# A change to a kernel

A Trainium2 kernel in Tile. Each change is traced through the code before it is run; then its result is given, and at the end why.

## The inputs

From the reference program:

~~~python
D_MODEL = 1024
BATCH = 1
SEQ = 256
DEPTH = 2
GRID_W = 64
CTX_LEN = 256
N_MIXERS = 2
CHUNK = 64
EPS = 1e-6
N_ADA = 6
M_HEADS = 4
M_DV = D_MODEL // M_HEADS
M_DK = M_DV // 2
M_CONV = 3
M_QK = M_HEADS * M_DK
M_V = M_HEADS * M_DV
M_PROJ = 2 * M_QK + 2 * M_V + 4 * M_HEADS
H_HEADS = 8
H_DK = 128
H_DV = D_MODEL // H_HEADS
H_K = H_HEADS * H_DK
H_V = H_HEADS * H_DV
H_PROJ = 3 * H_K + 2 * H_V
N_EXPERTS = 16
N_GROUPS = 4
E_PER_GROUP = N_EXPERTS // N_GROUPS
TOP_K = 2
D_EXPERT = 512
N_MLSTM = (DEPTH + 1) // 2
N_HGRN = DEPTH // 2
kernel_name = 'hybrid_mlstm_hgrn2_moe_dit'
_drawn_inputs = setup_inputs
def setup_inputs(seed: int = 0) -> dict:
    key = jax.random.key(seed)
    ks = iter(jax.random.split(key, 32))
    f32 = jnp.float32
    def w(shape, fan_in, scale=1.0):
        return (scale * fan_in ** -0.5) * jax.random.normal(next(ks), shape, f32)
    def gain(shape):
        return 1.0 + 0.05 * jax.random.normal(next(ks), shape, f32)
    def small(shape, s=0.02):
        return s * jax.random.normal(next(ks), shape, f32)
    forget_base = jnp.linspace(3.0, 6.0, M_HEADS, dtype=f32)
    zeros_h = jnp.zeros((M_HEADS,), f32)
    gate_base = jnp.concatenate([zeros_h, forget_base, zeros_h, forget_base])
    return {
        'x': jax.random.normal(next(ks), (BATCH, SEQ, D_MODEL), f32),
        'c': jax.random.normal(next(ks), (BATCH, D_MODEL), f32),
        'ctx': jax.random.normal(next(ks), (BATCH, CTX_LEN, D_MODEL), f32),
        'c_ctx': jax.random.normal(next(ks), (D_MODEL,), f32),
        'ada_w': w((DEPTH, D_MODEL, N_ADA * D_MODEL), D_MODEL, 0.5),
        'ada_b': small((DEPTH, N_ADA * D_MODEL)),
        'norm_mix_g': gain((DEPTH, D_MODEL)),
        'norm_ffn_g': gain((DEPTH, D_MODEL)),
        'final_g': gain((D_MODEL,)),
        'm_w_in': w((N_MLSTM, D_MODEL, M_PROJ), D_MODEL),
        'm_conv_w': w((N_MLSTM, M_CONV, 2 * M_QK), M_CONV),
        'm_conv_b': small((N_MLSTM, 2 * M_QK)),
        'm_gate_b': gate_base + small((N_MLSTM, 4 * M_HEADS), 0.1),
        'm_head_g': gain((N_MLSTM, M_V)),
        'm_w_out': w((N_MLSTM, M_V, D_MODEL), M_V),
        'h_w_in': w((N_HGRN, D_MODEL, H_PROJ), D_MODEL),
        'h_lower_bounds': small((DEPTH, 2 * H_K), 0.1),
        'h_head_g': gain((N_HGRN, H_V)),
        'h_w_out': w((N_HGRN, H_V, D_MODEL), H_V),
        'router_w': w((D_MODEL, N_EXPERTS), D_MODEL),
        'router_bias': small((N_EXPERTS,), 0.01),
        'e_w_gate': w((DEPTH, N_EXPERTS, D_MODEL, D_EXPERT), D_MODEL),
        'e_w_up': w((DEPTH, N_EXPERTS, D_MODEL, D_EXPERT), D_MODEL),
        'e_w_down': w((DEPTH, N_EXPERTS, D_EXPERT, D_MODEL), D_EXPERT),
    }
def setup_inputs(seed=0):
    import zlib
    import numpy as np
    out = dict(_drawn_inputs(seed))
    spreads = {}
    factors = {'m_conv_b': 8.0, 'm_head_g': 3.044, 'h_lower_bounds': 8.0, 'h_head_g': 2.81}
    for name, (base, spread) in spreads.items():
        noise = np.random.default_rng([zlib.crc32(name.encode()), seed]).standard_normal(out[name].shape)
        drawn = base * np.exp(spread * noise) if base else spread * noise
        out[name] = __import__('jax').numpy.asarray(drawn.astype(out[name].dtype))
    for name, factor in factors.items():
        out[name] = (out[name] * factor).astype(out[name].dtype)
    return out
~~~

## The kernel

This version passes the check below. Parts that the changes do not touch are left out, as marked.

~~~python
import math
from contextlib import ExitStack
import concourse.bass as bass
import concourse.tile as tile
from concourse import mybir
from concourse.masks import make_identity
import concourse._compat as _compat
def _warn_once_fixed(msg, *args, **kwargs):
    kwargs.pop("level", None)
_compat.warn_once_per_call_stack = _warn_once_fixed
_compat.log.warn_once_per_call_stack = _warn_once_fixed
FT = mybir.dt.float32
FR = mybir.dt.float32r
I32 = mybir.dt.int32
U32 = mybir.dt.uint32
AF = mybir.ActivationFunctionType
OP = mybir.AluOpType
AX = mybir.AxisListType
ET = mybir.EngineType
PSUM = bass.MemoryType.PSUM
DRAM = bass.MemoryType.DRAM
D = 1024
KT = 8
# ... lines 24 to 30 stand in the diff
    def __init__(self, tc, st):
        self.tc, self.nc = tc, tc.nc
        nc = self.nc
        self.const = st.enter_context(tc.tile_pool(name="const", bufs=1))
        self.wp = st.enter_context(tc.tile_pool(name="wp", bufs=NW))
        self.res = st.enter_context(tc.tile_pool(name="res", bufs=1))
        self.wk = st.enter_context(tc.tile_pool(name="wk", bufs=2))
        self.ps = st.enter_context(tc.tile_pool(name="ps", bufs=2, space=PSUM))
        self.dr = st.enter_context(tc.tile_pool(name="dr", bufs=1, space=DRAM))
        self.wx = {}
        self.plan, self.loaded, self.free = [], 0, 0
        self.queue, self.limit, self.later = [], None, []
        self.units, self.ready, self.la = [], [], 1
        self.loads = nc.sync
    def constants(self):
        nc = self.nc
        self.ident = self.const.tile([128, 128], FT, name="ident")
        make_identity(nc, self.ident)
        self.ones = self.const.tile([128, 128], FT, name="ones")
        nc.gpsimd.memset(self.ones, 1.0)
        self.upper = self.const.tile([128, 128], FT, name="upper")
        nc.gpsimd.affine_select(out=self.upper, in_=self.ones, pattern=[[1, 128]], compare_op=OP.is_gt,
                                fill=0.0, base=0, channel_multiplier=-1)
    def psum(self, tag, shape=(128, 512)):
        return self.ps.tile(list(shape), FT, name=tag, tag=tag, bufs={"mm": 4, "s": 2, "bc": 2}[tag])
    def add(self, key, src, shape, pool="p"):
        self.plan.append((key, src, shape, pool))
    def pump(self):
        while self.loaded < (len(self.plan) if self.limit is None else self.limit):
            key, src, shape, pool = self.plan[self.loaded]
            if pool != "p" and pool not in self.wx:
                return
            if sum(1 for e in self.plan[self.free:self.loaded] if e[3] == pool) >= SLOTS[pool]:
                return
            t = self.slot(pool)
            v = t[:, 0:shape[0] * shape[1]].rearrange("p (k n) -> p k n", k=shape[0])
            now, self.later = src + self.later, []
            if key == ("m", 0):
                now, self.later = now[:2], now[2:]
            for o, sl, ap in [(v, *x) if len(x) == 2 else x for x in now]:
                for k in range(0, 8, 4) if key[0] == "e" and key[2] > NE - 3 and key[3] < 2 else (None,):
                    ks = slice(None) if k is None else slice(k, k + 4)
                    self.loads.dma_start(o[:, ks, sl], ap[:, ks])
            self.later = [(v, *x) for x in self.later]
            self.queue.append((key, v))
            self.loaded += 1
    def slot(self, pool):
        if pool == "q":
            return self.wx["q"]
        return (self.wp if pool == "p" else self.wx[pool]).tile([128, 4096], FT, name="w", tag="w")
    def take(self, key):
        self.pump()
        i = [q[0] for q in self.queue].index(key)
        return self.queue.pop(i)[1]
    def done(self, n=1):
        self.free += n
        self.pump()
    def unit(self):
        if not self.ready:
            self.prep_unit()
        u = self.ready.pop(0)
        while self.units and len(self.ready) < self.la:
            key = self.units[0][0]
            if key is not None and key != self.cur[0] and all(q[0] != key for q in self.queue):
                break
            self.prep_unit()
        return u
    cur = (None, None)
    alt = turn = False
    def prep_unit(self, pool=False):
        key, fn, last = self.units.pop(0)
        if key is not None and key != self.cur[0]:
            self.cur = (key, self.take(key))
        self.turn = not self.turn
        self.ready.append(self.split(fn(self.cur[1]), pool or self.alt and self.turn))
        if last:
            self.done()
    def add_units(self, key, views):
        for i, fn in enumerate(views):
            self.units.append((key, fn, i == len(views) - 1))
# ... lines 111 to 133 left out
    ROWS = dict(c=0, nm=2, nf=4, cw=6, cb=9, mg=10, hg=11, lb=12)
    def vector_loads(self, c, c_ctx, norm_mix_g, norm_ffn_g, conv_w, conv_b, m_head_g, h_head_g, lower):
# ... lines 136 to 141 left out
        for a, src in (("c", c_ctx[None, :]), (1, c), ("nm", norm_mix_g), ("nf", norm_ffn_g), ("cw", conv_w),
                       ("cb", conv_b), ("mg", m_head_g), ("hg", h_head_g),
# ... lines 144 to 173 left out
    def ada0_bias(self):
        nc = self.nc
        ab = self.ab0 = self.wk.tile([128, 512], FT, name="ab", tag="ab", bufs=2)
        nc.vector.memset(ab, 0.0)
        for j in range(4):
            src = self.ada_b[0][(j // 2) * D:(j // 2 + 1) * D].rearrange("(a t c) -> t a c", t=2, c=128)[j % 2]
            nc.gpsimd.dma_start(ab[32 * j:32 * j + 2].rearrange("p (a c) -> p a c", c=128), src.partition_broadcast(2))
    def ada0(self, norm):
        nc, ab = self.nc, self.ab0
        G = self.G1[0] = self.const.tile([128, 2, KT], FT, name="G01")
        for a in range(4):
# ... lines 185 to 192 left out
            nc.vector.tensor_tensor(m, p, ab[:, a * 128:(a + 1) * 128], op=OP.add)
# ... lines 194 to 203 left out
    def ada_bias(self, l, g):
        nc = self.nc
        ab = self.wk.tile([128, 512], FT, name="ab", tag="ab", bufs=2)
        nc.gpsimd.memset(ab, 0.0)
        for j in range(4):
            o = g * 2048 + j * 512
            nc.gpsimd.dma_start(ab[32 * j:32 * j + 2], self.ada_b[l][o:o + 512].partition_broadcast(2))
        self.bias.append(ab)
    def ada(self, l, g, ahead=None):
        nc = self.nc
        ab = self.bias.pop(0)
# ... lines 215 to 220 left out
        if ahead:
            self.ada_bias(*ahead)
        m = self.wk.tile([128, 512], FT, name="mr", tag="t3")
        for a in range(4):
# ... lines 225 to 231 left out
            nc.vector.tensor_tensor(m, p, m if a else ab, op=OP.add)
# ... lines 233 to 262 left out
        return self.wk.tile([128, 256], mybir.dt.bfloat16, name="junk", tag="junk", bufs=1)[:, 0:n]
# ... lines 264 to 276 left out
    def normT(self, l, S, cols=False, dg=None):
# ... lines 278 to 280 left out
        t = self.nt if dg is None else self.hp.tile([128, 4, D], FT, name="nt", tag="H")
        fs = [t[:, i // 2, (i % 2) * 512:(i % 2 + 1) * 512].rearrange("p (a b) -> p a b", a=2) for i in range(4)]
        self.hT = hi, lo
        early = dg is None
# ... lines 285 to 319 left out
        for c, g in enumerate(todo):
# ... lines 321 to 325 left out
            if early and g[0] == 1 or g is todo[-1]:
# ... lines 327 to 329 left out
    def tok_proj(self, xT, js, ps):
        js = list(js)
        ps += [self.psum("mm") for _ in range((len(js) + 1) // 2)]
        for kk in range(0, KT, 4):
            u = self.unit()
            for i, j in enumerate(js):
                for k in range(4):
                    self.mm3(ps[i // 2][:, (i % 2) * 256:(i % 2) * 256 + 256],
                             [x[:, kk + k, j * 128:(j + 1) * 128] for x in xT], [x[:, k] for x in u],
# ... lines 339 to 407 left out
    def m_conv(self, h, a, p):
# ... lines 409 to 414 left out
        nc.scalar.activation(y.rearrange("p a b -> p (a b)"), p, AF.Identity, scale=cw(1),
                             bias=self.cols[:, c, self.ROWS["cb"]:self.ROWS["cb"] + 1])
# ... lines 417 to 419 left out
    def m_proj(self, h, hT, out, ys=None):
        nc, mp = self.nc, self.mp
        if ys is None:
# ... lines 423 to 451 left out
    def m_core(self, h, q, k, V, H):
        nc, mp = self.nc, self.mp
        nm, Wt, pos = [], [], ({}, {})
        for d in range(2):
# ... lines 456 to 462 left out
            Wt.append(mp.tile([128, 10, 128], FT, name=f"W{d}", tag=f"W{d}"))
        for s in range(4):
# ... lines 465 to 468 left out
            for d in range(2):
                W = Wt[d]
# ... lines 471 to 474 left out
                for r0, r1 in self.runs([t for t in ts if t != s]):
                    nc.scalar.activation(W[:, at[r0]:at[r0] + r1 - r0],
                                         nm[d][0][:, r0 * 128:r1 * 128].rearrange("p (a b) -> p a b", b=128),
                                         AF.Exp, bias=a)
                nc.scalar.activation(W[:, at[s]], nm[d][1][:, s], AF.Exp, bias=a)
                for r0, r1 in self.runs(ts):
                    x = W[:, at[r0]:at[r0] + r1 - r0]
# ... lines 482 to 646 left out
    def h_proj(self, h, hT, out):
# ... lines 648 to 650 left out
        T = hq.tile([128, 3, 256], FT, name="T", bufs=2)
# ... lines 652 to 654 left out
        for a in range(3):
# ... lines 656 to 677 left out
            P = f[:, 256:512]
            if d == 0:
                v.memset(P[:, 255:256], 1.0)
                v.tensor_tensor_scan(P[:, 254::-1], f[:, 255:0:-1], self.one255, 1.0, op0=OP.mult, op1=OP.mult)
            else:
                v.memset(P[:, 0:1], 1.0)
                v.tensor_tensor_scan(P[:, 1:256], f[:, 0:255], self.one255, 1.0, op0=OP.mult, op1=OP.mult)
            v.scalar_tensor_tensor(Kc[:, d], s[:, 0:256], om, P, op0=OP.mult, op1=OP.mult)
            v.tensor_tensor(X[:, 1 - d, 256:], q, T[:, d], op=OP.mult)
            yield
    def h_core(self, h, pr, I, O):
# ... lines 689 to 695 left out
        def prep(a):
            hh = 1 << a
            nb = 256 // hh
            T = tl[-1]
# ... lines 700 to 754 left out
        T = tl[-1]
# ... lines 756 to 820 left out
    def route(self, l, S, side, rows):
        nc, wk, mo, v = self.nc, self.h2p, self.mo, self.nc.vector
        J = len(S)
        T = self.T = J * 128
# ... lines 825 to 856 left out
        def ranks(q, n, r):
            C = wk.tile([128, n, 4, 3], FT, name=f"rc{n}", bufs=1)
# ... lines 859 to 904 left out
        P = self.pickP(0, 0)
        if J > 3:
            modulated(3)
        x0 = self.pickM(0, 0, P)
# ... lines 909 to 914 left out
        self.x0 = self.xpose(x0, 0)
# ... lines 916 to 930 left out
        NB = T // 64
        fl = wk.tile([1, NB, NE], FT, name="flf", bufs=1)
        self.fl = mo.tile([1, NB, NE], I32, name="fl", bufs=1)
        self.lv = mo.tile([1, NE], I32, name="lv", bufs=1)
        self.anym = mo.tile([1, 1], I32, name="anym", bufs=1)
        v.tensor_tensor(fl, p[0:1, None, 64:64 + NE].to_broadcast([1, NB, NE]), self.blk[:, :NB], op=OP.is_gt)
        v.tensor_tensor(self.lv, fl[:, 1], fl[:, 2], op=OP.add)
        with nc.allow_low_precision(reason="zero or one"):
            v.tensor_reduce(self.anym, fl[:, self.NP], axis=AX.X, op=OP.max)
        v.tensor_copy(self.fl, fl)
# ... lines 941 to 943 left out
        self.kind = mo.tile([1, self.NP, NE], I32, name="kind", bufs=1)
        v.tensor_tensor(self.kind, fh[:, 0:self.NP], fl[:, 1:self.NP + 1], op=OP.add)
        self.late = mo.tile([1, 1], I32, name="late", bufs=1)
        with nc.allow_low_precision(reason="zero or one"):
            v.tensor_reduce(self.late, fl[:, 1, NE - 2:], axis=AX.X, op=OP.max)
# ... lines 949 to 951 left out
        if self.chip:
# ... lines 953 to 955 left out
        if not self.chip:
# ... lines 957 to 965 left out
        yield
        for i in sorted(set(side)):
            sj = [(k, j) for k, j in kj if side[j] == i]
            for k, j in sj:
                nc.tensor.matmul(p2[:, 1 + i], A[:, k, j], B[:, k, j], start=(k, j) == sj[0], stop=(k, j) == sj[-1])
            nc.scalar.activation(self.sw[:, i], p2[:, 1 + i], AF.Copy)
    def paired_tokens(self):
        self.tkp = self.mo.tile([128, 2, NE // 2], FT, name="tkp", bufs=1)
        first = self.tk.rearrange("p (i s b) -> p s i b", s=2, b=8)[:, :, :, 0]
        for h in range(2):
            for o in range(2):
                r = slice(64 * o, 64 * o + 64)
                self.nc.gpsimd.tensor_copy(self.tkp[r, h], first[r, h ^ o])
    NP, AHEAD, MORE = 3, 4, 2
    def moe_tiles(self, late=False):
        nc = self.nc
        if late:
            if self.chip:
                v = [self.spare[:, i, h * 512:(h + 1) * 512] for i in range(2) for h in range(2)]
                self.yp = v[:2], v[2:]
                self.yt = [v, *self.xg[1:]]
            else:
                two = lambda shape, name: [self.ml.tile(shape, FT, name=f"{name}{i}") for i in range(2)]
                self.xTb, self.sgb, self.aTb = two([128, 4, 128], "xTb"), two([64, 512], "sgb"), two([128, 256], "aTb")
                tiles = lambda name, n: [self.ml.tile([128, 512], FT, name=f"{name}{i}") for i in range(n)]
                self.yt = [tiles("ya", 4), tiles("yb", 2), tiles("yc", 1)]
                self.yp = None, self.xg[0][3:5]
            for x in self.yt[0] if self.chip else sum(self.yt, []):
                nc.gpsimd.memset(x, 0.0)
            if not self.chip:
                self.paired_tokens()
            return
        tiles = lambda name, n: [self.mo.tile([128, 512], FT, name=f"{name}{i}", bufs=1) for i in range(n)]
        if self.chip:
            tmp = [self.wk.tile([128, 512], FT, name=f"t{i}", tag=f"t{i // 2 + 2}") for i in range(4)]
            self.aT0, *self.aTb = [tmp[0][:, k * 256:k * 256 + 256] for k in (0, 1, 1)]
            self.cb = [tmp[1][:, k * 256:k * 256 + 256] for k in range(2)]
            self.xg = [tiles("xa", 1), tmp[2:] + [self.rwG[self.l].rearrange("p i k n -> p (i k n)")], tiles("xc", 1)]
            self.it2 = self.mo.tile([128, self.T], I32, name="it2", bufs=1)
        else:
            self.xg = [tiles("xa", self.AHEAD + 1), tiles("xb", self.MORE + 1), tiles("xc", self.MORE + 1)]
    def fill(self):
        nc = self.nc
        for x in sum(self.xg, [])[1:]:
            nc.gpsimd.memset(x, 0.0)
        if self.chip:
            self.tokens(self.it2)
    def tokens(self, t):
        self.it2 = t
        self.nc.gpsimd.iota(t, pattern=[[2, self.T]], base=0, channel_multiplier=0)
    def xtile(self, e, b):
        return self.xg[b][e % len(self.xg[b])]
    def ytile(self, e, b):
        if not self.chip and (e, b) == (NE - 2, 2):
            return self.yt[0][3]
        return self.yt[b][e % len(self.yt[b])]
    def gather(self, e, b, x=None):
        nc = self.nc
        a = e * 8 + b
        nc.gpsimd.indirect_dma_start(
            out=self.xtile(e, b) if x is None else x, out_offset=None,
            in_=self.H2.rearrange("t (h c) -> (t h) c", h=2),
            in_offset=bass.IndirectOffsetOnAxis(ap=self.ix[:, a:a + 1], axis=0),
            bounds_check=2 * self.T - 1, oob_is_err=False)
    def scatter(self, e, b):
        nc = self.nc
        c = e * 8 + b
        nc.gpsimd.memset(self.spacer, 0.0)
        i = nc.gpsimd.indirect_dma_start(
            out=self.SD.rearrange("t (h c) -> (t h) c", h=2),
            out_offset=bass.IndirectOffsetOnAxis(ap=self.ix[:, c:c + 1], axis=0),
            in_=self.ytile(e, b), in_offset=None,
            bounds_check=2 * self.T - 1, oob_is_err=False, compute_op=OP.add)
        for x, d in self.scat:
            if d == e or d // 4 != e // 4:
                self.tc.declare_no_dep(i.ins, x.ins, reason="rows of other tokens")
        self.scat.append((i, e))
    def pickP(self, e, b):
        v, J = self.nc.vector, self.T // 128
        t = self.pos
# ... lines 1046 to 1052 stand in the diff
        P = E[:, 0:J]
        v.tensor_tensor(P, P, E[:, J:], op=OP.add)
        return P
    def pickM(self, e, b, P):
        p = self.psum("s" if b else "bc")
        J = self.T // 128
        for j in range(J):
            for h in range(2):
                self.nc.tensor.matmul(p[64 * h:64 * h + 64], P[:, j], self.hs[j][:, h * 512:(h + 1) * 512], start=j == 0,
                                      stop=j == J - 1)
        x = self.xtile(e, min(b, 2))
        self.nc.scalar.activation(x, p, AF.Copy)
        return x
    def xpose(self, x, b, xT=None):
        nc = self.nc
        p = self.psum("s" if b else "bc")
        for q in range(4):
            nc.tensor.transpose(p[:, q * 128:(q + 1) * 128], x[:, q * 128:(q + 1) * 128], self.ident)
        if xT is None:
            xT = self.xT(b)
        nc.scalar.activation(xT.rearrange("p a b -> p (a b)"), p, AF.Copy)
        return xT
    def xT(self, b):
        return self.xTb[b - 1] if b else self.mo.tile([128, 4, 128], FT, name="xT", bufs=2)
    def hidden(self, arm=0):
        return self.sgb[arm - 1] if arm else self.wk.tile([128, 512], FT, name="sg", tag="ab")[0:64]
    def gate_up(self, W, xT, arm=0, few=False, mid=None, a=None):
        nc = self.nc
        p = self.psum("s" if arm else "mm")
        g = 32 if few else 64
        n = 8 * g
        for k in range(KT):
            if mid and k == KT // 2:
                next(mid)
            x = xT[:, k % 4, (k // 4) * 64:(k // 4) * 64 + g]
            for i in range(0, 128, g):
                nc.tensor.matmul(p[i:i + g, 0:n], x, W[i // 64][:, k, i * 8 % 512:i * 8 % 512 + n],
                                 start=k == 0, stop=k == KT - 1)
        a = (self.hidden(arm) if a is None else a)[:, 0:n]
        nc.scalar.activation(a, p[0:64, 0:n], AF.Silu)
        nc.vector.tensor_tensor(a, a, p[64:128, 0:n], op=OP.mult)
        return a
    def downT(self, a, arm=0):
        nc = self.nc
        pt = self.psum("s" if arm else "bc")
        n = a.shape[1] // 128
        for f in range(n):
            nc.tensor.transpose(pt[:, f * 64:(f + 1) * 64], a[:, f * 128:(f + 1) * 128], self.ident[:64, :64])
        if arm:
            aT = self.aTb[arm - 1]
        else:
            aT = self.aT0 if self.chip else self.wk.tile([128, 512], FT, name="aT", tag="t2")
        aT = aT[:, 0:64 * n].rearrange("p (a b) -> p a b", a=n)
        nc.scalar.activation(aT, pt[:, 0:64 * n].rearrange("p (a b) -> p a b", a=n), AF.Copy)
        return aT
    def downM(self, W, aT, arm=False):
        p = self.psum("s" if arm else "mm")
        few = aT.shape[1] == 2
        g = 32 if few else 64
        n = 8 * g
        for f in range(4):
            x = aT[:, f % 2, f // 2 * 32:f // 2 * 32 + 32] if few else aT[:, f]
            for i in range(128 // g):
                self.nc.tensor.matmul(p[g * i:g * i + g, 0:n], x, W[2][:, f, i * n:(i + 1) * n],
                                      start=f == 0, stop=f == 3)
        return p
    def paired(self, e):
        return self.chip or e > NE - 3
    def weigh(self, p, e, b, y=None, few=False):
        v = self.nc.vector
        c = e * 8 + b
        pair = self.paired(e) and b == 0
        swap = pair and e % 2
        y = self.ytile(e, b) if y is None else y
        if few:
            part = [(slice(64 * h, 64 * h + 32), slice(256 * q, 256 * q + 256),
                     slice(64 * h + 32 * q, 64 * h + 32 * q + 32)) for h in range(2) for q in range(2)]
        else:
            part = [(r, slice(0, 512), r) for r in ((slice(0, 64), slice(64, 128)) if pair else (slice(0, 128),))]
        z = self.wk.tile([128, 512], FT, name="ze", tag="t3") if 0 in self.g2 else None
        for r, x, o in part:
            q = p[o, 0:x.stop - x.start]
            w = r
            if pair:
                h = r.start // 64
                y = self.yp[e // 2 % 2][h]
                a = 64 * (h ^ swap)
                w = slice(a, a + r.stop - r.start)
            v.scalar_tensor_tensor(y[w, x], q, self.sw[r, 1, c:c + 1], self.g2[1][r, x], op0=OP.mult, op1=OP.mult)
            if 0 in self.g2:
                v.scalar_tensor_tensor(z[w, x], q, self.sw[r, 0, c:c + 1], self.g2[0][r, x], op0=OP.mult, op1=OP.mult)
                if x.stop == 512:
                    v.tensor_tensor(y[w], y[w], z[w], op=OP.add)
    def arms(self, f, n, engines):
        nc = self.nc
# ... lines 1148 to 1154 stand in the diff
        c = e * 8 + b
        if self.chip:
            P = self.cb[min(b, 2) - 1]
        else:
            P = self.xtile(e + 1, b)[:, 0:self.T] if b < self.NP else self.xg[1][2][:, 0:self.T]
        self.nc.vector.tensor_scalar(P, self.it2, self.tk[:, c:c + 1], None, op0=OP.is_equal)
        return P
    def choices(self, i):
        if self.chip:
            P = self.wk.tile([128, 512], FT, name="c", tag="ab") if i == NE // 2 - 1 else self.ml.tile(
                [128, 512], FT, name="c")
            Ps = [P[:, h * self.T:(h + 1) * self.T] for h in range(2)]
        else:
            Ps = [self.xg[0][2], self.yt[0][2]]
        for h in range(2):
            self.nc.vector.tensor_scalar(Ps[h], self.it2, self.tkp[:, h, i:i + 1], None, op0=OP.is_equal)
        return Ps
    def combine(self, e, b, y=None, P=None, after=None):
        nc = self.nc
        two = type(P) is list
        if not two:
            y = self.ytile(e, b) if y is None else y
            P = self.choice(e, b) if P is None else P
        for j, s in enumerate(self.S):
            for h in range(2):
                p = self.psum("s" if b else "mm")
                t = slice(j * 128, (j + 1) * 128)
                if two:
                    nc.tensor.matmul(p, P[h][:, t], self.yp[e // 2 % 2][h], start=True, stop=True)
                else:
                    o = slice(64 * h, 64 * h + 64)
                    nc.tensor.matmul(p, P[o, t], y[o], start=True, stop=True)
                x = s[:, h * 512:(h + 1) * 512]
                nc.vector.tensor_tensor(x, x, p, op=OP.add)
            if after:
                after(j)
    def pairs(self, j, i):
        for h in range(2):
            self.nc.tensor.matmul(self.acc[2 * j + h], self.C[i][h][:, j * 128:(j + 1) * 128], self.yp[i][h],
                                  start=i == 0, stop=i == 1)
    def more(self, W, e, b):
        if b >= self.T // 64:
            return
        for arm in self.arms(self.fl[:, b, e:e + 1], 2, "gpav"):
            if arm == 1:
                if W is None:
                    W = []
                    for i, w in enumerate(self.ew):
                        n = w.shape[2]
                        t = self.slot(("x", "x", "z" if self.chip else "y")[i]).rearrange("p (k n) -> p k n", n=n)
                        self.nc.gpsimd.dma_start(t, w[e].rearrange("(k p) f -> p k f", p=128))
                        W.append(t)
                x, y = self.xg[2][0], self.yt[2][0]
                if self.chip:
                    x = self.pickM(e, b, self.pickP(e, b))
                else:
                    self.gather(e, b, x)
                a = self.gate_up(W, self.xpose(x, 1), 1)
                self.weigh(self.downM(W, self.downT(a, 1), True), e, b, y)
                self.combine(e, b, y)
                self.more(W, e, b + 1)
    def down(self, a, b, ahead=None):
        if ahead and not self.chip:
            ahead()
        t = self.downT(a, b)
        if ahead and self.chip:
            ahead()
        return t
    def blocks(self, W, e, b, a, more, ahead=None, t=None):
        if not more:
# ... lines 1225 to 1231 stand in the diff
            self.finish(W, e, b, t)
            if kind == 0:
                self.finish(W, e, b + 1, self.downT(a2, b + 1), True)
            else:
                self.blocks(W, e, b + 1, a2, kind == 2 and b + 2 < self.NP)
            if self.chip and (kind < 2 or b + 2 == self.NP):
                self.warm(1)
                for i in range(1, b + 2):
                    self.combine(e, i, P=self.cb[i - 1])
    def finish(self, W, e, b, t, few=False):
        if self.chip and b:
            self.choice(e, b)
        self.weigh(self.downM(W, t, b > 0), e, b, few=few)
    def fetch(self, e):
        if e + self.AHEAD < NE and not self.chip:
            self.gather(e + self.AHEAD, 0)
        if e + self.MORE < NE:
            self.moves(self.gather, e + self.MORE)
    def experts(self, l, route):
        nc, chip = self.nc, self.chip
        nxt = self.x0
        for e in range(NE):
            xT, last = nxt, e == NE - 1
            W = [self.take(("e", l, e, i)) for i in range(3)]
            P = C = None
            if chip:
                if not last:
                    P = self.pickP(e + 1, 0)
                if e in (3, 5, 7, 9):
                    C = self.choices((e - 3) // 2)
                if e in (10, 12):
                    self.combine(e - 2, 0, P=self.choices(e // 2 - 1))
                if last:
                    self.C = [self.choices(i) for i in (e // 2 - 1, e // 2)]
            elif e == NE - 4:
                self.tokens(self.xg[0][1].bitcast(I32)[:, 0:self.T])
            elif e == NE - 2:
                self.limit = None
            elif last:
                C = self.choices(NE // 2 - 1)
                self.warm(3)
            if e:
                self.fetch(e)
            nxt = None if last else self.xT(0)
            sg = self.hidden()
            if chip:
                self.xTb, self.sgb = [xT] * 2, [sg] * 2
            def run(few, more=False):
                a = self.gate_up(W, xT, few=few, mid=None if e else route, a=sg)
                if e == 0:
                    next(route, None)
                    yield
                if not last:
                    x = self.pickM(e + 1, 0, P) if P is not None else self.xtile(e + 1, 0)
                elif chip:
                    self.warm(1)
                ahead = None if last else lambda: self.xpose(x, 0, nxt)
                if few:
                    self.finish(W, e, 0, self.down(a, 0, ahead), True)
                elif e == 0:
                    t = self.down(a, 0, ahead) if chip else self.xpose(x, 0, nxt)
                    for arm in self.arms(self.fl[:, 1, 0:1], 2, "pav"):
                        self.blocks(W, 0, 0, a, arm, None, t if chip else None)
                else:
                    self.blocks(W, e, 0, a, more, ahead)
            if e == 0:
                yield from run(False)
                self.fetch(e)
            else:
                for kind in self.arms(self.kind[:, 0, e:e + 1], 3, "pav"):
                    for _ in run(kind == 0, kind == 2):
                        pass
            if not last:
                if not self.paired(e):
                    self.scatter(e, 0)
                    self.moves(self.scatter, e)
                self.done(3)
                if C:
                    self.combine(e - 3, 0, P=C)
        if not chip:
            self.C = C
    def moe_chunks(self, l, wg, wu, wd):
        r = lambda w: w.rearrange("(k p) f -> p k f", p=128)
        for i in range(3 * NE):
            e, m = divmod(i, 3)
# ... lines 1317 to 1323 stand in the diff
                          for j in range(T // 128)], (1, 4096), "q")
    def moe_layer(self, l, S, side, pools, ew, whole=None):
        nc = self.nc
        J = len(S)
        chip = self.chip = l > 0
        self.T = J * 128
        self.ew = [w[l] for w in ew]
        with ExitStack() as ph:
            self.mo = ph.enter_context(self.pool(f"mo{l}", 2))
            self.wx["x"] = ph.enter_context(self.pool(f"wx{l}", SLOTS["x"]))
            self.l, self.S = l, S
            with self.pool(f"h2{l}", 1, "right") as self.h2p:
                rows, self.g2 = {}, {}
                for i in sorted(set(side)):
                    rows[3, i] = self.row(l, i, 3, self.h2p.tile([128, D], FT, name=f"r3{i}"), nc.sync)
                    t = self.g2[i] = self.mo.tile([128, 512], FT, name=f"g2{i}", bufs=1)
                    for h in range(2):
                        nc.sync.dma_start(t[64 * h:64 * h + 64], self.MD[l][i, 5 * D + h * 512:5 * D + (h + 1) * 512]
                                          .partition_broadcast(64))
                self.pump()
                self.moe_tiles()
                route = self.route(l, S, side, rows)
                next(route)
                if chip:
                    self.wx["z"] = ph.enter_context(self.pool(f"wz{l}", SLOTS["z"]))
                    self.pump()
                else:
                    self.save(whole, 3)
                    self.limit = next(i for i, e in enumerate(self.plan) if e[0] == ("S",))
                    self.wx["q"] = whole
                self.fill()
                experts = self.experts(l, route)
                next(experts)
            if not chip:
                pools.close()
            self.ml = ph.enter_context(self.pool(f"ml{l}", 1))
            if not chip:
                self.wx["y"] = ph.enter_context(self.pool(f"wy{l}", SLOTS["y"], "right"))
                self.loads = nc.gpsimd
                self.pump()
                self.loads = nc.sync
            if chip:
                self.wx["w"] = ph.enter_context(self.pool(f"ww{l}", SLOTS["w"]))
                self.pump()
            self.moe_tiles(late=True)
            for _ in experts:
                pass
            self.done(3)
            if not chip:
                self.take(("S",))
            if chip:
                self.acc = [self.psum(x) for x in ("bc", "bc", "mm", "mm")]
                for j in range(2):
                    self.pairs(j, 0)
            for arm in self.arms(self.anym if chip else self.late, 2, "gpav"):
                if arm == 1:
                    if not chip:
                        for e in (NE - 2, NE - 1):
                            self.moves(self.combine, e, "pv")
                    for arm in self.arms(self.anym, 2, "gpav"):
                        if arm == 1:
                            for e in range(NE):
                                self.more(None, e, self.NP)
            if chip:
                self.last()
            if chip:
                for j in range(2):
                    self.pairs(j, 1)
                    for h in range(2):
                        x = S[j][:, h * 512:(h + 1) * 512]
                        nc.vector.tensor_tensor(x, x, self.acc[2 * j + h], op=OP.add)
                    self.last(j)
                self.last(J)
                pools.close()
                self.wx = {}
                return
            self.warm(3)
            rs = []
            dg = self.wk.tile([128, J, 128], FT, name="dg", tag="t3")
            def after(j):
# ... lines 1404 to 1409 left out
            self.combine(NE - 1, 0, P=self.C, after=after)
# ... lines 1411 to 1413 left out
def weave(main, others):
    for _ in main:
        for o in list(others):
            if next(o, others) is others:
                others.remove(o)
def body(tc, x, c, ctx, c_ctx, ada_w, ada_b, norm_mix_g, norm_ffn_g, final_g, m_w_in, m_conv_w, m_conv_b, m_gate_b,
# ... lines 1420 to 1422 left out
    with ExitStack() as st:
        n = Net(tc, st)
        st.enter_context(tc.manual_schedule())
        pool = n.pool = lambda name, bufs, side="left": tc.tile_pool(name=name, bufs=bufs, side=side, reuse_waits="tile")
# ... lines 1427 to 1644 left out
        def last(j=None):
            s = S[2:]
            if j is None:
# ... lines 1648 to 1672 left out
def kernel(**inputs):
# ... lines 1674 to 1678 left out
    for name in _INS:
        a = _np.ascontiguousarray(inputs[name])
        arrays[f"in_{name}_dram"] = a
        args.append(nc.dram_tensor(f"in_{name}_dram", a.shape, mybir.dt.from_np(a.dtype), kind="ExternalInput").ap())
    out = nc.dram_tensor("out_0_dram", (1, 256, 1024), FT, kind="ExternalOutput").ap()
# ... lines 1684 to 1687 left out
~~~

## The check

Each version is built for the chip and then run in the instruction-level simulator with its race detector on. The run must end, and the outputs must be finite and agree with the reference within bounds. A version can fail by a data race, a semaphore race, a deadlock, NaN or inf, wrong values, a read of memory that it has not written, or a refusal by the build. The simulator fills memory that was never written with NaN and refuses most reads of bytes that still belong to an earlier tile. Tile gives a tile its slot at its first write; tiles of one tag take their slots in the order in which the code first writes them, while other ready work may be reordered; a deadlock over slots is found when the kernel is built.

## Change 1, to the kernel above

~~~diff
--- before.py
+++ after.py
@@ -24,7 +24,7 @@
 NE = 16
 EPS = 1e-6
 NW = 4
-SLOTS = dict(p=NW, x=2, y=1, z=2, q=1, w=1)
+SLOTS = dict(p=NW, x=2, y=1, z=2, q=1, w=2)
 def view(t, off, dims):
     return bass.AP(tensor=t.tensor, offset=t.offset + off, ap=[list(t.ap[0])] + dims)
 class Net:
@@ -1046,7 +1046,7 @@
         if e or b:
             t = self.wk.tile([128, 2, J], FT, name="pt")
             v.tensor_scalar(t, self.pos, -512.0 * e - 64.0 * b, None, op0=OP.add)
-        E = self.yt[0][0] if b else self.wk.tile([128, 512], FT, name="pe", tag="ab")
+        E = self.cb[1] if b else self.wk.tile([128, 512], FT, name="pe", tag="ab")
         E = E[:, 0:J * 128].rearrange("p (k s) -> p k s", s=64)
         v.tensor_tensor(E, self.iotaS[:, None, 0:64].to_broadcast([128, 2 * J, 64]),
                         t.rearrange("p k j -> p (k j)")[:, :, None].to_broadcast([128, 2 * J, 64]), op=OP.is_equal)
@@ -1148,7 +1148,7 @@
         eng = dict(g=(ET.Pool, nc.gpsimd), p=(ET.PE, nc.tensor), a=(ET.Activation, nc.scalar), v=(ET.DVE, nc.vector))
         return self.tc.Switch({eng[x][0]: eng[x][1].value_load(f, min_val=0, max_val=n - 1) for x in engines}, n)
     def moves(self, move, e, engines="g"):
-        for arm in self.arms(self.lv[:, e:e + 1], 3, engines):
+        for arm in self.arms(*((self.fl[:, 1, e:e + 1], 2) if self.chip else (self.lv[:, e:e + 1], 3)), engines):
             for b in range(1, 1 + arm):
                 move(e, b)
     def choice(self, e, b):
@@ -1225,7 +1225,8 @@
             self.finish(W, e, b, t or self.down(a, b, ahead))
             return
         xT = self.xT(b + 1)
-        self.xpose(self.xtile(e, b + 1), b + 1, xT)
+        x = self.pickM(e, 2, self.pickP(e, 2)) if self.chip and b else self.xtile(e, b + 1)
+        self.xpose(x, b + 1, xT)
         t = t or self.down(a, b, ahead)
         for kind in self.arms(self.kind[:, b + 1, e:e + 1], 3, "pav"):
             a2 = self.gate_up(W, xT, b + 1, kind == 0)
@@ -1317,7 +1318,7 @@
             w = (wg, wu, wd)[m][l, e]
             n = w.shape[1]
             self.add(("e", l, e, m), [(slice(0, n), r(w))], (4096 // n, n),
-                     "ppppxxyp"[i % 8] if l == 0 and i > 40 else ("ppppxxyq"[i % 8], "ppppxxzzw"[i % 9])[l])
+                     "ppppxxyp"[i % 8] if l == 0 and i > 40 else ("ppppxxyq"[i % 8], "ppppxxzzww"[i % 10])[l])
     def sums(self, T):
         self.SD = self.dr.tile([T, D], FT, name="SD")
         self.add(("S",), [(slice(j * D, (j + 1) * D), self.SD[j * 128:(j + 1) * 128][:, None, :])
~~~

### Trace

1. Diff, in order.
 - `SLOTS` w becomes 2, so pool `ww1` holds two [128, 4096] FT slots instead of one.
 - `pickP` with b nonzero builds E in `self.cb[1]` instead of `self.yt[0][0]`.
 - `moves` on `chip` switches on `self.fl[:, 1, e:e+1]` with 2 arms, so only b = 1 moves.
 - `blocks` on `chip` with b = 1 picks block 2 by `pickM(e, 2, pickP(e, 2))` into `xg[2][0]`, PSUM tag "s".
 - `moe_chunks` for l = 1 uses the period "ppppxxzzww".

2. Chunk order. The period of 10 holds p=4, x=2, z=2, w=2, exactly `SLOTS`. `pump` counts `plan[free:loaded]` per pool; any window of ten chunks fills every pool and no more. Expert 0 takes chunks 0..2, all p. Chunk 8 (w) stops at `pool not in self.wx` until `ww1` opens, and expert 0 does not need it. Expert 2 takes 6, 7, 8 after `ww1` is open; expert 15 takes 45, 46, 47 (x, z, z). `done(3)` frees in plan order, so no cycle over slots appears.

3. `cb[1]` as E. On chip J = 2, so E needs 256 columns; `self.cb` gives `tmp[1][:, 256:512]`, which fits. `tensor_scalar` and `tensor_tensor` run on DVE and all operands start at partition 0. Does the later choice clobber the one-hot? At b = 1 the order is pickP writes `cb[1]`, PE reads it in `pickM`, then `finish(W, e, 2, ...)` calls `choice(e, 2)`, which writes `cb[1]`. Tile sees the same tile and orders the write after the read. `cb[0]` holds `choice(e, 1)` separately. In `more`, pickP precedes combine's `choice` in the same way.

4. `blocks` inside the Switch. Its engines are "pav"; pickP uses DVE, pickM PE and ACT, so all are in the Switch. `pickM` takes "s", `xpose(x, 2, xT)` takes "s", `downT` arm 1 takes "s": three in sequence through two slots, each evacuated by ACT before its reuse. `pickM` writes all 128 partitions of `xg[2][0]`, including zeros for empty rows. `weigh(e, 2)` writes the same tile as y only after the transpose has read it. `hs` and `pos` must be live; `pickM(e + 1, 0, P)` uses them up to expert 14 and `more` after that.

5. `moves`. The star expression gives `arms(f, n, engines)`, with f an I32 flag of 0 or 1 and max 1. Arm 1 gathers b = 1 into `xg[1][(e+2)%3]`, clear of experts e and e+1. Scatter and combine through `moves` are reached only off chip. Any block 2 of chip is now picked, so no gather is missing. Route lines that load experts 0 and 1 are left out.

6. Space of the second w slot: 4096 × 4 = 16 KiB per partition. Is there room in layer 1? Live while the experts run:
 - p 64, x 32, z 32, w 32: 160 KiB.
 - `wk`: t2, t3, ab at two 2 KiB slots each, plus junk 0.5: 12.5.
 - `mo`: xa 2, xc 2, it2 1, xT 4, g2 2: 11. `ml` c: 2.
 - The two S tiles of 1024 floats: 8. `spare`, two by 1024 floats: 8. `hs`, two by 1024 floats: 8, read through expert 14 while `spare` holds `yp`, so distinct.
 - `rwG[1]` 2; ident, ones and upper 1.5.
 The sum is 160 + 12.5 + 11 + 2 + 24 + 3.5 = 213 KiB, before sw, ix, tk, iota, cols and the rest. The Trainium skill's SBUF page gives 224 KiB active and about 208 KiB usable after the descriptor scratch. With w = 1 the same list is 197.

7. Does anything in the diff give the 16 KiB back? `xc`, `spare` and `cb` all stay allocated. `h2p` is already closed when `ww1` opens, and the list does not count it. The allocations of S, `spare` and `hs` are left out, as is any setting of the scratch size; a smaller scratch is the one thing that could make 213 fit. Layer 0 by the same method has p 64, x 32, q 16, y 16, xg 22, `ml` 24, `wk` 12.5 and about 12 more, near 200, which also suits a limit near 208.

8. Weighing. The pick of block 2, the `cb[1]` reuse, the flag switch and the chunk order all close. The second w slot exceeds the usable space by about 5 KiB on the visible tiles alone, and the build would meet that before anything runs. The doubt lies in the unseen allocations and scratch size. The forecast is that the build refuses the kernel for lack of SBUF when `ww1` is opened.

Verdict before the run: the build refuses it (chance of passing: 42 in 100).

### Result

The version was refused by the build.

~~~text
ValueError: Not enough space for pool "ww1" with 32 kb per partition, max_allocated=0 in MemoryType.SB. There was 18 kb per partition left
  Pool allocated at kernel.py:1367
  line 1686, in kernel: body(tc, *args, out[0])
  line 1424, in body: with ExitStack() as st:
~~~

## Trying a fix

Step 6 found it: `w=2` makes `ww1` ask for 32 kb where 18 kb is left, 14 short. One 16 kb slot fits. The period must return too: chunks 18 and 19 are both w, and expert 6 takes both together.

~~~diff
--- before.py
+++ after.py
@@ -25,5 +25,5 @@
 EPS = 1e-6
 NW = 4
-SLOTS = dict(p=NW, x=2, y=1, z=2, q=1, w=2)
+SLOTS = dict(p=NW, x=2, y=1, z=2, q=1, w=1)
 def view(t, off, dims):
     return bass.AP(tensor=t.tensor, offset=t.offset + off, ap=[list(t.ap[0])] + dims)
@@ -1319,5 +1319,5 @@
             n = w.shape[1]
             self.add(("e", l, e, m), [(slice(0, n), r(w))], (4096 // n, n),
-                     "ppppxxyp"[i % 8] if l == 0 and i > 40 else ("ppppxxyq"[i % 8], "ppppxxzzww"[i % 10])[l])
+                     "ppppxxyp"[i % 8] if l == 0 and i > 40 else ("ppppxxyq"[i % 8], "ppppxxzzw"[i % 9])[l])
     def sums(self, T):
         self.SD = self.dr.tile([T, D], FT, name="SD")
~~~

With one slot `ww1` asks for 16 kb of the 18 kb left, and the nine-chunk period matches `SLOTS` again, as in the passing version. The pick of block 2, `cb[1]` and the two-arm gather switch stay and now run for the first time. Their order over `xg[2][0]`, `cb[1]` and the two "s" slots closes on paper. The remaining risk is a left-out line of `route` that still depends on block 2 being gathered. Chance of passing: 84 in 100.

The patched version passed the check.

The run confirms that `ww1` fits with one slot and that the retained hunks pass together in the simulator; the patched version was not run on a chip. No run tested the pick of block 2, E in `self.cb[1]` or the two-arm switch alone. The forecast's words "now run for the first time" say more than the run shows: both versions build the pick of block 2 and E in `self.cb[1]` only under flags read at run time, and nothing printed shows that an expert of layer 1 had enough tokens to reach block 2. The patch cures the fault by taking back the second w slot with its ten-chunk period, and keeps the other three hunks. The forecast's risk in `route` was a guess at left-out lines.

## Why change 1 failed

The rule that decides comes from the builder: a pool must fit, with all its slots, in the space per partition that the pools still open leave. Before the change the single slot of 16 KiB fitted in the 18 KiB left, with 2 KiB over, at the line that opens `self.wx["w"]`. No hunk of change 1 returns space: moving E from `self.yt[0][0]` to `self.cb[1]` only swaps one existing tile for another.

On a chip. The build refuses this version, so no program exists and nothing reaches a chip.

The trace in hindsight. Steps 6 and 7 decided it: a second slot of 16 KiB, and nothing in the diff that gives it back. The shortage was larger than the "about 5 KiB on the visible tiles alone" of step 8, which left sw, ix, tk and the other small tiles out. The entries of step 6 for S, `spare` and `hs` rested on left-out allocations, as step 7 admits, and the scratch size came from the skill page, not from the code; the result settles that the total does not fit. The conclusions on `cb[1]`, the flag switch and the pick of block 2 in steps 3 to 5 were not run in the refused version. The patched version keeps all three and passed.

To carry over. When a change raises a pool's slot count, multiply the slot's bytes per partition by all of the pool's slots, not only the added ones, and compare with the space left when that pool is opened, after every earlier pool still open; then check in the same way each pool that is opened later while this one is still open.
